# A change to a kernel

A Trainium2 kernel in Tile for eight cores. Each change is traced through the code before it is run; then its result is given, and at the end why.

## The inputs

From the reference program:

~~~python
D_MODEL = 1024
BATCH = 1
SEQ = 1024
DEPTH = 1
SB_HEADS = 16
SB_HEAD_DIM = 64
SB_WIDTH = SB_HEADS * SB_HEAD_DIM
SB_BLOCK = 128
GLA_HEADS = 4
GLA_KEY_WIDTH = D_MODEL // 2
GLA_VALUE_WIDTH = D_MODEL
GLA_DK = GLA_KEY_WIDTH // GLA_HEADS
GLA_DV = GLA_VALUE_WIDTH // GLA_HEADS
GLA_GATE_RANK = 16
GLA_GATE_TAU = 16.0
GLA_CHUNK = 64
D_FF = -(-8 * D_MODEL // (3 * 256)) * 256
RMS_EPS = 1e-6
IN_SIZES = (SB_WIDTH, SB_WIDTH, SB_WIDTH,
            GLA_KEY_WIDTH, GLA_KEY_WIDTH, GLA_VALUE_WIDTH, GLA_VALUE_WIDTH, GLA_GATE_RANK,
            D_MODEL, D_MODEL)
IN_WIDTH = sum(IN_SIZES)
kernel_name = "hybrid_stickbreak_gla_gated_block"
_drawn_inputs = setup_float32
def setup_float32(seed: int = 0) -> dict:
    key = jax.random.key(0)
    ks = jax.random.split(key, 16)
    f32 = jnp.float32
    nrm = lambda k, shape, fan_in: jax.random.normal(k, shape, f32) * (fan_in ** -0.5)
    gain = lambda k, shape: 1.0 + 0.02 * jax.random.normal(k, shape, f32)
    return {
        "x": jax.random.normal(ks[0], (BATCH, SEQ, D_MODEL), f32),
        "norm1_g": gain(ks[1], (DEPTH, D_MODEL)),
        "w_in": nrm(ks[2], (DEPTH, D_MODEL, IN_WIDTH), D_MODEL),
        "sb_q_norm_g": gain(ks[3], (DEPTH, SB_HEAD_DIM)),
        "sb_k_norm_g": gain(ks[4], (DEPTH, SB_HEAD_DIM)),
        "gla_gate_w2": nrm(ks[5], (DEPTH, GLA_GATE_RANK, GLA_KEY_WIDTH), GLA_GATE_RANK),
        "gla_gate_b": 0.1 * jax.random.normal(ks[6], (DEPTH, GLA_KEY_WIDTH), f32),
        "gla_out_norm_g": gain(ks[7], (DEPTH, GLA_DV)),
        "w_branch_sb": nrm(ks[8], (DEPTH, SB_WIDTH, D_MODEL), SB_WIDTH),
        "w_branch_gla": nrm(ks[9], (DEPTH, GLA_VALUE_WIDTH, D_MODEL), GLA_VALUE_WIDTH),
        "w_out": nrm(ks[10], (DEPTH, D_MODEL, D_MODEL), D_MODEL),
        "norm2_g": gain(ks[11], (DEPTH, D_MODEL)),
        "w_ffn_gate": nrm(ks[12], (DEPTH, D_MODEL, D_FF), D_MODEL),
        "w_ffn_up": nrm(ks[13], (DEPTH, D_MODEL, D_FF), D_MODEL),
        "w_ffn_down": nrm(ks[14], (DEPTH, D_FF, D_MODEL), D_FF),
    }
def setup_float32(seed=0):
    import zlib
    import numpy as np
    out = dict(_drawn_inputs(seed))
    spreads = {}
    factors = {'norm1_g': 3.243,
     'sb_q_norm_g': 22.578,
     'sb_k_norm_g': 29.11,
     'gla_gate_b': 3.792,
     'gla_out_norm_g': 8.0,
     'norm2_g': 11.349}
    for name, (base, spread) in spreads.items():
        noise = np.random.default_rng([zlib.crc32(name.encode()), seed]).standard_normal(out[name].shape)
        drawn = base * np.exp(spread * noise) if base else spread * noise
        out[name] = __import__('jax').numpy.asarray(drawn.astype(out[name].dtype))
    for name, factor in factors.items():
        out[name] = (out[name] * factor).astype(out[name].dtype)
    return out
def setup_inputs():
    return {k: jnp.asarray(v).astype(jnp.bfloat16) for k, v in setup_float32(0).items()}
~~~

## The kernel

This version passes the check below. Lines that stand in the diff are not repeated here, as marked.

~~~python
from contextlib import ExitStack
import concourse.bass as bass
from concourse import mybir
F32 = mybir.dt.float32
BF = mybir.dt.bfloat16
FP = mybir.dt.float16
AF = mybir.ActivationFunctionType
ALU = mybir.AluOpType
# ... lines 9 to 14 stand in the diff
def kernel(tc, ins, outs):
    nc = tc.nc
    out = outs[0]
    x = ins["x"][0]
    w_in = ins["w_in"][0].rearrange("(ko p) n -> p ko n", p=128)
    w_bsb = ins["w_branch_sb"][0].rearrange("(ko p) n -> p ko n", p=128)
    w_bgla = ins["w_branch_gla"][0].rearrange("(ko p) n -> p ko n", p=128)
    w_out = ins["w_out"][0].rearrange("(ko p) n -> p ko n", p=128)
    w_gate = ins["w_ffn_gate"][0].rearrange("(ko p) n -> p ko n", p=128)
    w_up = ins["w_ffn_up"][0].rearrange("(ko p) n -> p ko n", p=128)
    w_down = ins["w_ffn_down"][0].rearrange("(ko p) n -> p ko n", p=128)
    es = ExitStack()
    with es:
        pers = es.enter_context(tc.sbuf_pool(name="pers", bufs=1))
        big = es.enter_context(tc.sbuf_pool(name="big", bufs=1))
        KB = 1024
        ps = es.enter_context(tc.psum_pool(name="ps", bufs=1))
        def mm_ps():
            return ps.tile([128, 512], F32, name="mm", tag="mm", bufs=3)
        def z_ps():
            return ps.tile([128, 512], F32, name="z", tag="z", bufs=2)
        def tr_ps(dt):
            return ps.tile([128, 8, 128], dt, name="tr", tag="tr", bufs=2)
        def o_ps():
# ... lines 39 to 79 stand in the diff
        nc.scalar.dma_start(out=gb[:], in_=ins["gla_gate_b"][0].rearrange("(p o) -> p o", o=1))
        gqk = pers.tile([128, 2], BF, name="gqk")
        for j, nm in enumerate(("sb_q_norm_g", "sb_k_norm_g")):
# ... lines 83 to 88 stand in the diff
        S = p1.tile([128, 8, 128], BF, name="S")
        nc.vector.memset(S[:], 0.0)
        ngb = pers.tile([128, 1], F32, name="ngb")
        nc.vector.tensor_scalar(out=ngb[:], in0=gb[:], scalar1=-1.0, scalar2=None, op0=ALU.mult)
        gsc = pers.tile([128, 1], F32, name="gsc")
        nc.vector.tensor_tensor(out=gsc[:], in0=gqk[:, 0:1], in1=gqk[:, 1:2], op=ALU.mult)
        nc.vector.tensor_scalar(out=gsc[:], in0=gsc[:], scalar1=0.125, scalar2=None, op0=ALU.mult)
# ... lines 96 to 112 stand in the diff
                nc.tensor.transpose(tp[:, ko, :], xn[:, ko * 128:(ko + 1) * 128], ident_f[:])
            nc.vector.tensor_tensor(out=hT[:, :, b * 128:(b + 1) * 128], in0=tp[:],
# ... lines 115 to 126 stand in the diff
        lrT = p1.tile([16, 8, 128], BF, name="lrT")
        nc.vector.tensor_copy(out=lrT[:], in_=lrT_ps[0:16])
        sp = p1.tile([128, 8, 128], F32, name="sp", tag="d", bufs=3)
# ... lines 130 to 149 stand in the diff
            return p1.tile([128, 8, 128], BF, name="e", tag="e", bufs=2)
        def ref(blk, pos):
            v = cs[:].rearrange("p a b -> p (a b)").rearrange("p (n l) -> p n l", l=blk)
# ... lines 153 to 159 stand in the diff
            d = dtile()
            v, r = ref(blk, h - 1)
            eng.tensor_tensor(out=blkview(d, blk), in0=v, in1=r, op=ALU.subtract)
            e = etile()
            ev, dv = blkview(e, blk), blkview(d, blk)
            nc.scalar.activation(out=ev[:, :, 0:h], in_=dv[:, :, 0:h], func=AF.Exp, scale=1.0 / 16)
            nc.scalar.activation(out=ev[:, :, h:blk], in_=dv[:, :, h:blk], func=AF.Exp, scale=-1.0 / 16)
            kq = p1.tile([128, 8, 128], BF, name="kq%d" % blk)
            kv = blkview(kq, blk)
            nc.vector.tensor_tensor(out=kv[:, :, 0:h], in0=ev[:, :, 0:h], in1=blkview(kT, blk)[:, :, 0:h], op=ALU.mult)
            nc.vector.tensor_tensor(out=kv[:, :, h:blk], in0=ev[:, :, h:blk], in1=blkview(qT, blk)[:, :, h:blk], op=ALU.mult)
            kqs.append(kq)
        kq64, kq32 = kqs
        d = dtile()
        v, r = ref(32, 15)
        nc.vector.tensor_tensor(out=blkview(d, 32), in0=v, in1=r, op=ALU.subtract)
        nc.vector.tensor_scalar(out=flat(d), in0=flat(d), scalar1=1280.0, scalar2=-1280.0, op0=ALU.min, op1=ALU.max)
        kqD = []
        for src, sgn in ((kT, 1.0 / 16), (qT, -1.0 / 16)):
            e = etile()
            nc.scalar.activation(out=e[:], in_=d[:], func=AF.Exp, scale=sgn)
            t = p1.tile([128, 8, 128], BF, name="kqD", tag="kqD", bufs=2)
            nc.vector.tensor_tensor(out=t[:], in0=e[:], in1=src[:], op=ALU.mult)
            kqD.append(t)
        kD, qD = kqD
        e = etile()
        nc.scalar.activation(out=e[:], in_=cs[:], func=AF.Exp, scale=-1.0 / 16)
        qi = p1.tile([128, 8, 128], BF, name="qi")
        nc.vector.tensor_tensor(out=qi[:], in0=e[:], in1=qT[:], op=ALU.mult)
        d = dtile()
        v, r = ref(128, 127)
        nc.gpsimd.tensor_tensor(out=d[:], in0=v, in1=r, op=ALU.subtract)
        e = etile()
        nc.scalar.activation(out=e[:], in_=d[:], func=AF.Exp, scale=1.0 / 16)
        kl = p1.tile([128, 8, 128], BF, name="kl")
# ... lines 195 to 226 stand in the diff
                             start=True, stop=True)
        nc.vector.tensor_copy(out=S[0:64, :, 64:128], in_=s64[0:64, :].rearrange("p (c i) -> p c i", c=8))
        s32 = mm_ps()
        for c in range(8):
            for hh in range(2):
                o0 = 64 * hh
                nc.tensor.matmul(s32[o0:o0 + 32, c * 32:(c + 1) * 32], lhsT=kq32[:, c, o0:o0 + 32],
                                 rhs=kq32[:, c, o0 + 32:o0 + 64], start=True, stop=True)
        for hh in range(2):
            o0 = 64 * hh
            nc.vector.tensor_copy(out=S[o0:o0 + 32, :, o0 + 32:o0 + 64],
                                  in_=s32[o0:o0 + 32, 0:256].rearrange("p (c i) -> p c i", c=8))
        sD = mm_ps()
        for c in range(8):
            for b in range(4):
                nc.tensor.matmul(sD[32 * b:32 * b + 32, c * 32:(c + 1) * 32], lhsT=kD[:, c, 32 * b:32 * b + 32],
                                 rhs=qD[:, c, 32 * b:32 * b + 32], start=True, stop=True,
                                 tile_position=(0, 32 * b))
        for b in range(4):
            sl = slice(32 * b, 32 * b + 32)
            nc.vector.tensor_tensor(out=S[sl, :, sl], in0=sD[sl, 0:256].rearrange("p (c i) -> p c i", c=8),
                                    in1=dmask[sl].unsqueeze(1).to_broadcast([32, 8, 32]), op=ALU.mult)
        tp = tr_ps(BF)
        for c in range(8):
            nc.tensor.transpose(tp[:, c, :], kl[:, c, :], ident_b[:])
        klr = p1.tile([128, 8, 128], BF, name="klr")
        nc.vector.tensor_copy(out=klr[:], in_=tp[:])
        st = []
        prev = None
        for n in range(2):
            up = mm_ps()
            for c4 in range(4):
                c = 4 * n + c4
                if c < 7:
                    nc.tensor.matmul(up[:, c4 * 128:(c4 + 1) * 128], lhsT=klr[:, c, :], rhs=gvlr[c][:, 0:128],
                                     start=True, stop=True)
            for c4 in range(4):
                c = 4 * n + c4
                if c == 7:
                    continue
                cur = p1.tile([128, 128], F32, name="state", tag="state", bufs=2)
                u = up[:, c4 * 128:(c4 + 1) * 128]
                if prev is None:
                    nc.vector.tensor_copy(out=cur[:], in_=u)
                else:
                    nc.vector.scalar_tensor_tensor(out=cur[:], in0=prev[:], scalar=dec[:, c, :], in1=u,
                                                   op0=ALU.mult, op1=ALU.add)
                sb = p1.tile([128, 128], BF, name="stb", tag="stb", bufs=7)
# ... lines 275 to 281 stand in the diff
                c = 4 * n + c4
                dst = op[:, c4 * 128:(c4 + 1) * 128]
# ... lines 284 to 478 stand in the diff
                cc.wait_inc(recv, inc, acquire=[rx[:, n]])
            nc.sync.dma_start(out=out[0, :, sl].rearrange("(r p) f -> p r f", p=128), in_=rx[:, n])
~~~

## The check

Each version is built for the chip and then run in the instruction-level simulator with its race detector on. The run must end, and the outputs must be finite and agree with the reference within bounds. A version can fail by a data race, a semaphore race, a deadlock, NaN or inf, wrong values, a read of memory that it has not written, or a refusal by the build. The simulator fills memory that was never written with NaN and refuses most reads of bytes that still belong to an earlier tile. Tile gives a tile its slot at its first write; tiles of one tag take their slots in the order in which the code first writes them, while other ready work may be reordered; a deadlock over slots is found when the kernel is built.

## Change 1, to the kernel above

~~~diff
--- before.py
+++ after.py
@@ -9,6 +9,9 @@
 AX = mybir.AxisListType
 GROUPS = [list(range(8))]
 EPS = 1e-6
+CW = 51200 + 256
+HT = 34 * 1024 + 768
+SL = [70 * 1024, 86 * 1024, 102 * 1024]
 def input_shard_spec():
     four = ("core_a", "core_b")
     return {"gla_gate_w2": (None, None, four), "gla_gate_b": (None, four)}
@@ -39,41 +42,66 @@
             return ps.tile([128, 512], F32, name="ops", tag="ops", bufs=1)
         ph1 = ExitStack()
         p1 = ph1.enter_context(tc.sbuf_pool(name="p1", bufs=1))
+        def after(inst, prev):
+            tc.add_manual_dep(inst.ins, prev.ins.name,
+                              mybir.DependencyInfo(mybir.DependencyClass.NoSync, mybir.DependencyReason.DATA),
+                              reason="act tables")
         pid_s = nc.sync.partition_id()
         pid_g = nc.gpsimd.partition_id()
-        pid_v = nc.vector.partition_id()
+        pid_a = nc.scalar.partition_id()
         ident_f = pers.tile([128, 128], FP, name="ident_f")
         ident_b = pers.tile([128, 128], BF, name="ident_b")
+        ident_w = pers.tile([128, 128], F32, name="ident_w")
         ones = pers.tile([128, 128], F32, name="ones")
         nc.vector.memset(ones[:], 1.0)
-        for idt in (ident_f, ident_b):
+        for idt in (ident_f, ident_b, ident_w):
             nc.gpsimd.affine_select(out=idt[:], in_=ones[:], pattern=[[-1, 128]], compare_op=ALU.is_equal,
                                     fill=0.0, base=0, channel_multiplier=1)
-        nhalf = pers.tile([128, 8], F32, name="nhalf")
+        nhalf = pers.tile([128, 16], F32, name="nhalf")
         nc.vector.memset(nhalf[:], -0.5)
+        epst = pers.tile([128, 1], F32, name="epst")
+        nc.vector.memset(epst[:], EPS)
+        onesb = pers.tile([128, 1], BF, name="onesb")
+        nc.vector.memset(onesb[:], 1.0)
+        bones = pers.tile([128, 128], BF, name="bones")
+        nc.vector.memset(bones[:], 0.0)
+        for h in range(2):
+            nc.vector.memset(bones[64 * h:64 * h + 64, 64 * h:64 * h + 64], 1.0)
         dmask = pers.tile([128, 32], F32, name="dmask")
         for b in range(4):
             nc.gpsimd.affine_select(out=dmask[32 * b:32 * b + 32, :], in_=ones[32 * b:32 * b + 32, 0:32],
                                     pattern=[[1, 32]], compare_op=ALU.is_ge, fill=0.0, base=0,
                                     channel_multiplier=-1)
         xts = []
-        for b in range(8):
-            xt = big.tile([128, 1024], BF, name="xt%d" % b, offset=(29 + 2 * b) * KB)
+        def load_x(b):
+            xt = big.tile([128, 1024], BF, name="xt%d" % b, offset=2 * b * KB)
             nc.sync.dma_start(out=xt[:], in_=x[b * 128:(b + 1) * 128, :])
             xts.append(xt)
+        w_row = big.tile([128, 8, 400], BF, name="w_row", offset=CW)
+        w_t = [big.tile([128, 8, 128], BF, name="w_t%d" % j, offset=CW + 6400 + 2048 * j) for j in range(6)]
+        def col(dst, off):
+            nc.sync.dma_start(out=dst, in_=w_in[:, :, bass.ds(off, 128)])
+        load_x(0)
+        load_x(1)
         g1 = pers.tile([128, 8], BF, name="g1")
         nc.scalar.dma_start(out=g1[:], in_=ins["norm1_g"][0].rearrange("(ko p) -> p ko", p=128))
-        w_glr = big.tile([128, 8, 144], BF, name="w_glr", offset=0)
-        nc.gpsimd.dma_start(out=w_glr[:, :, 0:128], in_=w_in[:, :, bass.ds(pid_g * 128 + 4096, 128)])
-        nc.gpsimd.dma_start(out=w_glr[:, :, 128:144], in_=w_in[:, :, 6144:6160])
-        w_gqk = big.tile([128, 2, 8, 128], BF, name="w_gqk", offset=2304)
-        hd = pid_g // 2
-        nc.gpsimd.dma_start(out=w_gqk[:, 0], in_=w_in[:, :, bass.ds(hd * 128 + 3072, 128)])
-        nc.gpsimd.dma_start(out=w_gqk[:, 1], in_=w_in[:, :, bass.ds(hd * 128 + 3584, 128)])
-        w_qkv = big.tile([128, 8, 384], BF, name="w_qkv", offset=2304 + 4096)
-        for j in range(3):
-            nc.sync.dma_start(out=w_qkv[:, :, j * 128:(j + 1) * 128],
-                              in_=w_in[:, :, bass.ds(pid_s * 128 + 1024 * j, 128)])
+        nc.gpsimd.dma_start(out=w_row[:, :, 128:144], in_=w_in[:, :, 6144:6160])
+        col(w_row[:, :, 0:128], pid_s * 128 + 4096)
+        load_x(2)
+        load_x(3)
+        col(w_row[:, :, 144:272], pid_s * 128 + 5120)
+        load_x(4)
+        col(w_row[:, :, 272:400], pid_s * 128 + 2048)
+        for b in range(5, 8):
+            load_x(b)
+        hd = pid_s // 2
+        w_sk, w_sq, w_gk, w_gq, w_gs, w_gg = w_t
+        col(w_sk[:], pid_s * 128 + 1024)
+        col(w_sq[:], pid_s * 128)
+        col(w_gk[:], hd * 128 + 3584)
+        col(w_gq[:], hd * 128 + 3072)
+        col(w_gg[:], pid_s * 128 + 7184)
+        col(w_gs[:], pid_s * 128 + 6160)
         w2 = pers.tile([16, 128], BF, name="w2")
         nc.scalar.dma_start(out=w2[:], in_=ins["gla_gate_w2"][0])
         gb = pers.tile([128, 1], BF, name="gb")
@@ -83,6 +111,14 @@
             for h in range(2):
                 nc.scalar.dma_start(out=gqk[64 * h:64 * h + 64, j:j + 1],
                                     in_=ins[nm][0].rearrange("(p o) -> p o", o=1))
+        gout = pers.tile([128, 128], BF, name="gout")
+        half = pid_a % 2
+        nc.scalar.dma_start(out=gout[:], in_=ins["gla_out_norm_g"][0][bass.ds(half * 128, 128)].unsqueeze(0)
+                            .to_broadcast([128, 128]))
+        g2 = pers.tile([128, 8], BF, name="g2")
+        nc.scalar.dma_start(out=g2[:], in_=ins["norm2_g"][0].rearrange("(ko p) -> p ko", p=128))
+        xo = pers.tile([128, 1024], BF, name="xo")
+        nc.sync.dma_start(out=xo[:], in_=x[bass.ds(pid_s * 128, 128), :])
         rmask = p1.tile([128, 8, 128], BF, name="rmask")
         nc.vector.memset(rmask[:], 1.0)
         nc.vector.memset(rmask[:, :, 0:1], 0.0)
@@ -96,17 +132,15 @@
         def rsqrt_mean(dst, ssum, n, w):
             nc.vector.tensor_scalar(out=dst, in0=ssum, scalar1=1.0 / n, scalar2=EPS, op0=ALU.mult, op1=ALU.add)
             nc.gpsimd.tensor_tensor(out=dst, in0=dst, in1=nhalf[:, 0:w], op=ALU.pow)
-        hT = big.tile([128, 8, 1024], FP, name="hT", offset=13 * KB)
-        hO = pers.tile([128, 8, 128], FP, name="hO")
-        gvlr = []
-        lrT_ps = None
+        hT = big.tile([128, 8, 1024], FP, name="hT", offset=HT)
+        gvlr, rsv = [], []
         for b in range(8):
-            junk = big.tile([128, 1024], BF, name="junk", offset=(49 + 2 * (b % 2)) * KB)
+            junk = big.tile([128, 1024], BF, name="junk", offset=20 * KB)
             ss = p1.tile([128, 1], F32, name="ss", tag="ss", bufs=2)
             nc.scalar.activation(out=junk[:], in_=xts[b][:], func=AF.Square, accum_out=ss[:])
             rs = p1.tile([128, 1], F32, name="rs", tag="rs", bufs=2)
             rsqrt_mean(rs[:], ss[:], 1024, 1)
-            xn = big.tile([128, 1024], FP, name="xn", offset=(45 + 2 * (b % 2)) * KB)
+            xn = big.tile([128, 1024], FP, name="xn", offset=(16 + 2 * (b % 2)) * KB)
             nc.vector.tensor_scalar(out=xn[:], in0=xts[b][:], scalar1=rs[:], scalar2=None, op0=ALU.mult)
             tp = tr_ps(FP)
             for ko in range(8):
@@ -115,12 +149,11 @@
                                     in1=g1[:].unsqueeze(2).to_broadcast([128, 8, 128]), op=ALU.mult)
             pp = mm_ps()
             for ko in range(8):
-                nc.tensor.matmul(pp[:, 0:144], lhsT=hT[:, ko, b * 128:(b + 1) * 128], rhs=w_glr[:, ko, :],
+                nc.tensor.matmul(pp[:, 0:144], lhsT=hT[:, ko, b * 128:(b + 1) * 128], rhs=w_row[:, ko, 0:144],
                                  start=ko == 0, stop=ko == 7)
             gv = p1.tile([128, 144], BF, name="gvlr", tag="gvlr", bufs=8)
             nc.scalar.activation(out=gv[:], in_=pp[:, 0:144], func=AF.Copy)
             gvlr.append(gv)
-        nc.vector.tensor_copy(out=hO[:], in_=hT[:, :, bass.ds(pid_v * 128, 128)])
         lrT_ps = tr_ps(BF)
         for b in range(8):
             nc.tensor.transpose(lrT_ps[0:16, b, :], gvlr[b][:, 128:144], ident_b[:])
@@ -130,20 +163,64 @@
         for n in range(2):
             pp = mm_ps()
             nc.tensor.matmul(pp[:], lhsT=w2[:], rhs=lrT[:, 4 * n:4 * n + 4, :], start=True, stop=True)
-            nc.scalar.activation(out=sp[:, 4 * n:4 * n + 4, :], in_=pp[:], func=AF.Softplus, scale=-1.0, bias=ngb[:])
+            last_sp = nc.scalar.activation(out=sp[:, 4 * n:4 * n + 4, :], in_=pp[:], func=AF.Softplus, scale=-1.0,
+                                           bias=ngb[:])
         cs = p1.tile([128, 8, 128], F32, name="cs")
         flat = lambda t: t[:].rearrange("p a b -> p (a b)")
         nc.vector.tensor_tensor_scan(out=flat(cs), data0=flat(rmask), data1=flat(sp), initial=0.0,
                                      op0=ALU.mult, op1=ALU.add)
+        def t_proj(w, n):
+            pp = mm_ps()
+            for ko in range(8):
+                nc.tensor.matmul(pp[:], lhsT=w[:, ko, :], rhs=hT[:, ko, n * 512:(n + 1) * 512],
+                                 start=ko == 0, stop=ko == 7)
+            return pp
+        sqT = p1.tile([128, 8, 128], FP, name="sqT")
+        skT = p1.tile([128, 8, 128], FP, name="skT")
+        lns = []
+        for n in range(2):
+            pp = t_proj(w_sk, n)
+            sqk = p1.tile([128, 512], BF, name="sqk", tag="sqk", bufs=2)
+            nc.scalar.activation(out=sqk[:], in_=pp[:], func=AF.Square)
+            zz = z_ps()
+            nc.tensor.matmul(zz[:], lhsT=bones[:], rhs=sqk[:], start=True, stop=True)
+            ln = p1.tile([128, 512], F32, name="ln", tag="ln", bufs=2)
+            last_ln = nc.scalar.activation(out=ln[:], in_=zz[:], func=AF.Ln, scale=1.0 / 64, bias=epst[:])
+            after(last_ln, last_sp)
+            lns.append((pp, ln))
+        for n, (pp, ln) in enumerate(lns):
+            a = nc.scalar.activation(out=ln[:], in_=ln[:], func=AF.Exp, scale=-0.5)
+            after(a, last_ln)
+            nc.vector.scalar_tensor_tensor(out=skT[:, 4 * n:4 * n + 4, :], in0=pp[:], scalar=gsc[:], in1=ln[:],
+                                           op0=ALU.mult, op1=ALU.mult)
+        qs = o_ps()
+        for n in range(2):
+            pp = t_proj(w_sq, n)
+            sqk = p1.tile([128, 512], BF, name="sqk", tag="sqk", bufs=2)
+            nc.scalar.activation(out=sqk[:], in_=pp[:], func=AF.Square)
+            nc.vector.tensor_copy(out=sqT[:, 4 * n:4 * n + 4, :], in_=pp[:])
+            for b4 in range(4):
+                b = 4 * n + b4
+                nc.tensor.matmul(qs[:, 2 * b:2 * b + 2], lhsT=sqk[:, b4 * 128:(b4 + 1) * 128],
+                                 rhs=bones[:, 0:128:64], start=True, stop=True)
+        nrq = p1.tile([128, 16], F32, name="nrq")
+        rsqrt_mean(nrq[:], qs[:, 0:16], 64, 16)
+        nc.vector.tensor_scalar(out=nrq[:], in0=nrq[:], scalar1=-1.0, scalar2=None, op0=ALU.mult)
         qT = p1.tile([128, 8, 128], BF, name="qT")
         kT = p1.tile([128, 8, 128], BF, name="kT")
-        for dst, j, sc in ((qT, 0, 128.0 ** -0.5), (kT, 1, 1.0)):
+        for dst, w, sc in ((kT, w_gk, 1.0), (qT, w_gq, 128.0 ** -0.5)):
             for n in range(2):
-                pp = mm_ps()
-                for ko in range(8):
-                    nc.tensor.matmul(pp[:], lhsT=w_gqk[:, j, ko, :], rhs=hT[:, ko, n * 512:(n + 1) * 512],
-                                     start=ko == 0, stop=ko == 7)
+                pp = t_proj(w, n)
                 nc.scalar.activation(out=dst[:, 4 * n:4 * n + 4, :], in_=pp[:], func=AF.Copy, scale=sc)
+        rr = p1.tile([128, 8, 128], FP, name="rr")
+        sv = p1.tile([128, 8, 128], FP, name="sv")
+        for b in range(8):
+            pp = mm_ps()
+            for ko in range(8):
+                nc.tensor.matmul(pp[:, 0:256], lhsT=hT[:, ko, b * 128:(b + 1) * 128], rhs=w_row[:, ko, 144:400],
+                                 start=ko == 0, stop=ko == 7)
+            nc.scalar.activation(out=rr[:, b, :], in_=pp[:, 0:128], func=AF.Copy)
+            nc.vector.tensor_copy(out=sv[:, b, :], in_=pp[:, 128:256])
         def dtile():
             return p1.tile([128, 8, 128], F32, name="d", tag="d", bufs=3)
         def etile():
@@ -153,7 +230,6 @@
             return v, v[:, :, pos:pos + 1].to_broadcast([128, 1024 // blk, blk])
         def blkview(t, blk):
             return t[:].rearrange("p a b -> p (a b)").rearrange("p (n l) -> p n l", l=blk)
-        last_exp = None
         kqs = []
         for blk, eng in ((128, nc.gpsimd), (64, nc.vector)):
             h = blk // 2
@@ -195,32 +271,14 @@
         nc.vector.tensor_tensor(out=kl[:], in0=e[:], in1=kT[:], op=ALU.mult)
         dec = p1.tile([128, 8, 1], F32, name="dec")
         last_exp = nc.scalar.activation(out=dec[:], in_=cs[:, :, 127:128], func=AF.Exp, scale=-1.0 / 16)
-        sqT = p1.tile([128, 8, 128], FP, name="sqT")
-        skT = p1.tile([128, 8, 128], FP, name="skT")
-        sv = []
-        for b in range(8):
-            pp = mm_ps()
-            for ko in range(8):
-                nc.tensor.matmul(pp[:, 0:384], lhsT=hT[:, ko, b * 128:(b + 1) * 128], rhs=w_qkv[:, ko, :],
-                                 start=ko == 0, stop=ko == 7)
-            sq = p1.tile([128, 256], F32, name="sq", tag="sq", bufs=2)
-            nc.scalar.activation(out=sq[:], in_=pp[:, 0:256], func=AF.Square)
-            ss4 = p1.tile([128, 4], F32, name="ss4", tag="ss4", bufs=2)
-            nc.vector.tensor_reduce(out=ss4[:], in_=sq[:].rearrange("p (h d) -> p h d", h=4), axis=AX.X, op=ALU.add)
-            rs4 = p1.tile([128, 4], F32, name="rs4", tag="rs4", bufs=2)
-            rsqrt_mean(rs4[:], ss4[:], 64, 4)
-            qkn = p1.tile([128, 256], FP, name="qkn", tag="qkn", bufs=2)
-            nc.vector.tensor_tensor(out=qkn[:].rearrange("p (h d) -> p h d", h=4),
-                                    in0=pp[:, 0:256].rearrange("p (h d) -> p h d", h=4),
-                                    in1=rs4[:].unsqueeze(2).to_broadcast([128, 4, 64]), op=ALU.mult)
-            v = p1.tile([128, 128], FP, name="sv", tag="sv", bufs=8)
-            nc.scalar.activation(out=v[:], in_=pp[:, 256:384], func=AF.Copy)
-            sv.append(v)
-            tp = tr_ps(FP)
-            nc.tensor.transpose(tp[:, 0, :], qkn[:, 0:128], ident_f[:])
-            nc.tensor.transpose(tp[:, 1, :], qkn[:, 128:256], ident_f[:])
-            nc.scalar.activation(out=sqT[:, b, :], in_=tp[:, 0, :], func=AF.Copy)
-            nc.vector.tensor_scalar(out=skT[:, b, :], in0=tp[:, 1, :], scalar1=gsc[:], scalar2=None, op0=ALU.mult)
+        gsend = big.tile([128, 8, 2, 128], BF, name="gsend", offset=CW)
+        grecv = pers.tile([128, 8, 2, 128], BF, name="grecv")
+        for j, w in ((0, w_gg), (1, w_gs)):
+            for n in range(2):
+                pp = t_proj(w, n)
+                a = nc.scalar.activation(out=gsend[:, 4 * n:4 * n + 4, j, :],
+                                         in_=pp[:].rearrange("p (c i) -> p c i", c=4), func=AF.Sigmoid)
+                after(a, last_exp)
         s64 = mm_ps()
         for c in range(8):
             nc.tensor.matmul(s64[0:64, c * 64:(c + 1) * 64], lhsT=kq64[:, c, 0:64], rhs=kq64[:, c, 64:128],
@@ -275,7 +333,15 @@
                 nc.scalar.activation(out=sb[:], in_=cur[:], func=AF.Copy)
                 st.append(sb)
                 prev = cur
-        o_gla = pers.tile([128, 8, 128], BF, name="o_gla")
+        sg = p1.tile([128, 8, 128], FP, name="sg")
+        a = nc.scalar.activation(out=sg[:], in_=rr[:], func=AF.Sigmoid)
+        after(a, last_exp)
+        sr = p1.tile([128, 8, 128], F32, name="sr", tag="d", bufs=3)
+        nc.gpsimd.tensor_tensor(out=sr[:], in0=sg[:], in1=rr[:], op=ALU.mult)
+        nc.gpsimd.tensor_tensor(out=sr[:], in0=sr[:], in1=gout[:].unsqueeze(1).to_broadcast([128, 8, 128]), op=ALU.mult)
+        osend = big.tile([128, 8, 130], BF, name="osend", offset=CW + 4096)
+        og = pers.tile([128, 8, 130], BF, name="og")
+        ss8 = pers.tile([128, 8], F32, name="ss8")
         for n in range(2):
             op = mm_ps()
             for c4 in range(4):
@@ -284,195 +350,189 @@
                 nc.tensor.matmul(dst, lhsT=S[:, c, :], rhs=gvlr[c][:, 0:128], start=True, stop=c == 0)
                 if c > 0:
                     nc.tensor.matmul(dst, lhsT=qi[:, c, :], rhs=st[c - 1][:], start=False, stop=True)
-            nc.scalar.activation(out=o_gla[:, 4 * n:4 * n + 4, :], in_=op[:], func=AF.Copy)
-        og = pers.tile([128, 8, 128], BF, name="og")
-        def all_to_all(dst, src):
+            cl = slice(4 * n, 4 * n + 4)
+            osq = p1.tile([128, 4, 128], BF, name="osq", tag="sqk", bufs=2)
+            opv = op[:].rearrange("p (c i) -> p c i", c=4)
+            nc.scalar.activation(out=osq[:], in_=opv, func=AF.Square)
+            nc.vector.tensor_tensor(out=osend[:, cl, 0:128], in0=opv, in1=sr[:, cl, :], op=ALU.mult)
+            nc.vector.tensor_reduce(out=ss8[:, cl], in_=osq[:], axis=AX.X, op=ALU.add)
+        nc.vector.tensor_copy(out=osend[:, :, 128], in_=ss8[:])
+        nc.vector.tensor_tensor(out=osend[:, :, 129], in0=ss8[:], in1=osend[:, :, 128], op=ALU.subtract)
+        def all_to_all(dst, src, pat="R p S f -> S p R f"):
             with tc.collective(replica_groups=GROUPS, shared_outs=[dst[:]], sems=1) as cc:
                 (recv,) = cc.sems
-                inc = cc.remote_dma_broadcast_einops(dst[:], src[:], remote_sem=recv, rearrange="R p S f -> S p R f")
+                inc = cc.remote_dma_broadcast_einops(dst[:], src[:], remote_sem=recv, rearrange=pat)
                 cc.wait_inc(recv, inc, acquire=[dst[:]])
-        all_to_all(og, o_gla)
+        all_to_all(og, osend)
         oT = pers.tile([128, 8, 128], FP, name="oT")
-        for i in (1, 3, 5, 7, 6, 4, 2, 0):
+        cnt = 0
+        for idx, i in enumerate((1, 3, 5, 7, 6, 4, 2, 0)):
             W = 128 * (i + 1)
+            nbs = [big.tile([128, 1024], F32, name="nb", offset=4 * ((cnt + h) % 3) * KB) for h in range(2)]
+            for c0 in range(0, W, 512):
+                wc = min(512, W - c0)
+                zs = [z_ps(), z_ps()]
+                for h in range(2):
+                    hp = slice(64 * h, 64 * h + 64)
+                    nc.tensor.matmul(zs[h][:, 0:wc], lhsT=sqT[hp, i, :],
+                                     rhs=skT[hp, c0 // 128:(c0 + wc) // 128, :], start=True, stop=True)
+                for h in range(2):
+                    a = nc.scalar.activation(out=nbs[h][:, c0:c0 + wc], in_=zs[h][:, 0:wc], func=AF.Sigmoid,
+                                             scale=nrq[:, 2 * i + h:2 * i + h + 1])
+                    after(a, last_exp)
             wTs = []
             for h in range(2):
-                hp = slice(64 * h, 64 * h + 64)
-                nb = big.tile([128, 1024], F32, name="nb", offset=(29 + 4 * h) * KB)
-                for c0 in range(0, W, 512):
-                    wc = min(512, W - c0)
-                    z = z_ps()
-                    nc.tensor.matmul(z[:, 0:wc], lhsT=sqT[hp, i, :],
-                                     rhs=skT[hp, c0 // 128:(c0 + wc) // 128, :], start=True, stop=True)
-                    a = nc.scalar.activation(out=nb[:, c0:c0 + wc], in_=z[:, 0:wc], func=AF.Sigmoid, scale=-1.0)
-                    if last_exp is not None:
-                        tc.add_manual_dep(a.ins, last_exp.ins.name,
-                                          mybir.DependencyInfo(mybir.DependencyClass.NoSync, mybir.DependencyReason.DATA),
-                                          reason="act tables")
+                nb = nbs[h]
                 nc.gpsimd.affine_select(out=nb[:, W - 128:W], in_=nb[:, W - 128:W], pattern=[[-1, 128]],
                                         compare_op=ALU.is_gt, fill=1.0, base=0, channel_multiplier=1)
-                P = big.tile([128, 1025], F32, name="P", offset=37 * KB + h * 4128)
+                P = big.tile([128, 1025], F32, name="P", offset=22 * KB + 4128 * (cnt % 3))
                 nc.vector.memset(P[:, W:W + 1], 1.0)
                 rev = nb[:, 0:W][:, ::-1]
                 nc.vector.tensor_tensor_scan(out=P[:, 0:W][:, ::-1], data0=rev, data1=rev, initial=1.0,
                                              op0=ALU.mult, op1=ALU.min)
-                w = big.tile([128, 1024], FP, name="w", offset=(46 + 2 * h) * KB)
+                w = big.tile([128, 1024], FP, name="w", offset=(12 + 2 * (cnt % 2)) * KB)
                 nc.gpsimd.tensor_tensor(out=w[:, 0:W], in0=P[:, 1:W + 1], in1=P[:, 0:W], op=ALU.subtract)
                 tp = tr_ps(FP)
                 for j in range(i + 1):
                     nc.tensor.transpose(tp[:, j, :], w[:, j * 128:(j + 1) * 128], ident_f[:])
-                wT = big.tile([128, 8, 128], FP, name="wT", offset=(50 + 2 * h) * KB)
+                wT = big.tile([128, 8, 128], FP, name="wT", offset=(16 + 2 * (cnt % 3)) * KB)
                 nc.scalar.activation(out=wT[:, 0:i + 1, :], in_=tp[:, 0:i + 1, :], func=AF.Copy)
                 wTs.append(wT)
+                cnt += 1
             op = o_ps()
             for j in range(i + 1):
                 for h in range(2):
-                    nc.tensor.matmul(op[64 * h:64 * h + 64, 0:128], lhsT=sv[j][:, 64 * h:64 * h + 64],
+                    nc.tensor.matmul(op[64 * h:64 * h + 64, 0:128], lhsT=sv[:, j, 64 * h:64 * h + 64],
                                      rhs=wTs[h][:, j, :], start=j == 0, stop=j == i)
             nc.scalar.activation(out=oT[:, i, :], in_=op[:, 0:128], func=AF.Copy)
-        RING = [54, 70, 86, 102]
+            if idx == 3:
+                all_to_all(grecv, gsend, "R p S j f -> S p R j f")
         def load(ap, off, nk=8, nn=1024):
-            t = big.tile([128, 8192], BF, name="wr", offset=off * KB)
+            t = big.tile([128, 8192], BF, name="wr", offset=off)
             v = t[:].rearrange("p (k n) -> p k n", k=nk)
             nc.sync.dma_start(out=v, in_=ap)
             return v
-        gout = pers.tile([128, 256], BF, name="gout")
-        nc.scalar.dma_start(out=gout[:], in_=ins["gla_out_norm_g"][0].unsqueeze(0).to_broadcast([128, 256]))
-        def row_mm(lhs, wv, n):
+        wbg = load(w_bgla, SL[0])
+        wbs = load(w_bsb, SL[1])
+        wo = load(w_out, SL[2])
+        def t_mm(wv, rhs, n):
             pp = mm_ps()
-            for ko in range(8):
-                nc.tensor.matmul(pp[:], lhsT=lhs[:, ko, :], rhs=wv[:, ko, n * 512:(n + 1) * 512],
-                                 start=ko == 0, stop=ko == 7)
-            return pp
-        wr = load(w_in[:, :, 5120:6144], RING[0])
-        sr = pers.tile([128, 1024], BF, name="sr")
-        for n in range(2):
-            pp = row_mm(hO, wr, n)
-            sg = pers.tile([128, 512], F32, name="sg", tag="sg", bufs=1)
-            nc.scalar.activation(out=sg[:], in_=pp[:], func=AF.Sigmoid)
-            nc.vector.tensor_tensor(out=sg[:], in0=sg[:], in1=pp[:], op=ALU.mult)
-            nc.gpsimd.tensor_tensor(out=sr[:, n * 512:(n + 1) * 512].rearrange("p (h d) -> p h d", h=2),
-                                    in0=sg[:].rearrange("p (h d) -> p h d", h=2),
-                                    in1=gout[:].unsqueeze(1).to_broadcast([128, 2, 256]), op=ALU.mult)
-        sgs = pers.tile([128, 1024], BF, name="sgs")
-        sgg = pers.tile([128, 1024], BF, name="sgg")
-        for dst, off, slot in ((sgg, 7184, 1), (sgs, 6160, 2)):
-            wv = load(w_in[:, :, off:off + 1024], RING[slot])
-            for n in range(2):
-                pp = row_mm(hO, wv, n)
-                nc.scalar.activation(out=dst[:, n * 512:(n + 1) * 512], in_=pp[:], func=AF.Sigmoid)
-        wbg = load(w_bgla, RING[3])
+            for q in range(4):
+                c0 = n * 512 + q * 128
+                for ko in range(8):
+                    nc.tensor.matmul(pp[:, q * 128:(q + 1) * 128], lhsT=wv[:, ko, c0:c0 + 128], rhs=rhs[:, ko, :],
+                                     start=ko == 0, stop=ko == 7)
+            return pp, pp[:].rearrange("p (c i) -> p c i", c=4)
+        xT = pers.tile([128, 8, 128], BF, name="xT")
+        tp = tr_ps(BF)
+        for ko in range(8):
+            nc.tensor.transpose(tp[:, ko, :], xo[:, ko * 128:(ko + 1) * 128], ident_b[:])
+        nc.vector.tensor_copy(out=xT[:], in_=tp[:])
         sq4 = pers.tile([128, 4], F32, name="sq4")
-        ogv = og[:].rearrange("p r f -> p (r f)")
-        for h in range(4):
-            junk2 = pers.tile([128, 256], BF, name="junk2", tag="junk2", bufs=2)
-            nc.scalar.activation(out=junk2[:], in_=ogv[:, h * 256:(h + 1) * 256], func=AF.Square,
-                                 accum_out=sq4[:, h:h + 1])
+        nc.vector.tensor_reduce(out=sq4[:], in_=og[:, :, 128:130].rearrange("p (h a) c -> p h a c", a=2),
+                                axis=AX.XY, op=ALU.add)
         rg = pers.tile([128, 4], F32, name="rg")
         rsqrt_mean(rg[:], sq4[:], 256, 4)
-        ogn = pers.tile([128, 1024], BF, name="ogn")
+        ogn = pers.tile([128, 8, 128], BF, name="ogn")
         for h in range(4):
-            sl = slice(h * 256, (h + 1) * 256)
-            nc.vector.scalar_tensor_tensor(out=ogn[:, sl], in0=ogv[:, sl], scalar=rg[:, h:h + 1], in1=sr[:, sl],
-                                           op0=ALU.mult, op1=ALU.mult)
-        def transpose8(dst, src, idt, dt):
-            tp = tr_ps(dt)
-            for ko in range(8):
-                nc.tensor.transpose(tp[:, ko, :], src[:, ko * 128:(ko + 1) * 128], idt[:])
-            nc.vector.tensor_copy(out=dst[:, 0:4, :], in_=tp[:, 0:4, :])
-            nc.scalar.activation(out=dst[:, 4:8, :], in_=tp[:, 4:8, :], func=AF.Copy)
+            sl = slice(2 * h, 2 * h + 2)
+            nc.vector.tensor_scalar(out=ogn[:, sl, :], in0=og[:, sl, 0:128], scalar1=rg[:, h:h + 1], scalar2=None,
+                                    op0=ALU.mult)
         ogT = pers.tile([128, 8, 128], BF, name="ogT")
-        transpose8(ogT, ogn, ident_b, BF)
-        t1 = pers.tile([128, 1024], BF, name="t1")
-        for n in range(2):
-            pp = row_mm(ogT, wbg, n)
-            nc.vector.tensor_tensor(out=t1[:, n * 512:(n + 1) * 512], in0=sgg[:, n * 512:(n + 1) * 512], in1=pp[:],
-                                    op=ALU.mult)
+        tp = tr_ps(BF)
+        for ko in range(8):
+            nc.tensor.transpose(tp[:, ko, :], ogn[:, ko, :], ident_b[:])
+        nc.vector.tensor_copy(out=ogT[:], in_=tp[:])
         oall = pers.tile([128, 8, 128], FP, name="oall")
         all_to_all(oall, oT)
-        wbs = load(w_bsb, 13)
-        wo = load(w_out, RING[0])
+        t1 = pers.tile([128, 8, 128], BF, name="t1")
+        for n in range(2):
+            cl = slice(4 * n, 4 * n + 4)
+            pp, pv = t_mm(wbg, ogT, n)
+            nc.vector.tensor_tensor(out=t1[:, cl, :], in0=pv, in1=grecv[:, cl, 0, :], op=ALU.mult)
         ph1.close()
         p2 = es.enter_context(tc.sbuf_pool(name="p2", bufs=1, reuse_waits="tile"))
-        xo = p2.tile([128, 1024], BF, name="xo")
-        nc.scalar.dma_start(out=xo[:], in_=x[bass.ds(nc.scalar.partition_id() * 128, 128), :])
-        g2 = p2.tile([128, 1024], BF, name="g2")
-        nc.scalar.dma_start(out=g2[:], in_=ins["norm2_g"][0].unsqueeze(0).to_broadcast([128, 1024]))
-        m = p2.tile([128, 1024], BF, name="m")
-        for n in range(2):
-            sl = slice(n * 512, (n + 1) * 512)
-            pp = row_mm(oall, wbs, n)
-            mt = p2.tile([128, 512], F32, name="mt", tag="mt", bufs=2)
-            nc.vector.tensor_tensor(out=mt[:], in0=sgs[:, sl], in1=pp[:], op=ALU.mult)
-            nc.vector.tensor_tensor(out=m[:, sl], in0=mt[:], in1=t1[:, sl], op=ALU.add)
         mT = p2.tile([128, 8, 128], BF, name="mT")
-        transpose8(mT, m, ident_b, BF)
-        x2 = p2.tile([128, 1024], F32, name="x2")
-        ssx = p2.tile([128, 2], F32, name="ssx")
-        for n in range(2):
-            sl = slice(n * 512, (n + 1) * 512)
-            pp = row_mm(mT, wo, n)
-            nc.vector.tensor_tensor(out=x2[:, sl], in0=xo[:, sl], in1=pp[:], op=ALU.add)
-            jk = p2.tile([128, 512], BF, name="jk", tag="jk", bufs=2)
-            nc.scalar.activation(out=jk[:], in_=x2[:, sl], func=AF.Square, accum_out=ssx[:, n:n + 1])
-        ss2 = p2.tile([128, 1], F32, name="ss2")
-        nc.vector.tensor_tensor(out=ss2[:], in0=ssx[:, 0:1], in1=ssx[:, 1:2], op=ALU.add)
+        for n in range(2):
+            cl = slice(4 * n, 4 * n + 4)
+            pp, pv = t_mm(wbs, oall, n)
+            mt = p2.tile([128, 4, 128], F32, name="mt", tag="mt", bufs=2)
+            nc.vector.tensor_tensor(out=mt[:], in0=pv, in1=grecv[:, cl, 1, :], op=ALU.mult)
+            nc.vector.tensor_tensor(out=mT[:, cl, :], in0=mt[:], in1=t1[:, cl, :], op=ALU.add)
+        x2g = p2.tile([128, 8, 128], BF, name="x2g")
+        x2h = p2.tile([128, 8, 128], FP, name="x2h")
+        x2q = p2.tile([128, 8, 128], BF, name="x2q")
+        for n in range(2):
+            cl = slice(4 * n, 4 * n + 4)
+            pp, pv = t_mm(wo, mT, n)
+            x2 = p2.tile([128, 4, 128], F32, name="x2", tag="x2", bufs=2)
+            nc.vector.tensor_tensor(out=x2[:], in0=pv, in1=xT[:, cl, :], op=ALU.add)
+            nc.vector.tensor_tensor(out=x2g[:, cl, :], in0=x2[:],
+                                    in1=g2[:, cl].unsqueeze(2).to_broadcast([128, 4, 128]), op=ALU.mult)
+            nc.scalar.activation(out=x2q[:, cl, :], in_=x2[:], func=AF.Square)
+            nc.gpsimd.tensor_copy(out=x2h[:, cl, :], in_=x2[:])
+        s2 = o_ps()
+        for ko in range(8):
+            nc.tensor.matmul(s2[:, 0:1], lhsT=x2q[:, ko, :], rhs=onesb[:], start=ko == 0, stop=ko == 7)
         rs2 = p2.tile([128, 1], F32, name="rs2")
-        rsqrt_mean(rs2[:], ss2[:], 1024, 1)
-        h2 = p2.tile([128, 1024], BF, name="h2")
-        for n in range(2):
-            sl = slice(n * 512, (n + 1) * 512)
-            nc.vector.scalar_tensor_tensor(out=h2[:, sl], in0=x2[:, sl], scalar=rs2[:], in1=g2[:, sl],
-                                           op0=ALU.mult, op1=ALU.mult)
-        h2T = p2.tile([128, 8, 128], BF, name="h2T")
-        transpose8(h2T, h2, ident_b, BF)
+        rsqrt_mean(rs2[:], s2[:, 0:1], 1024, 1)
+        dg = p2.tile([128, 128], F32, name="dg")
+        nc.vector.tensor_scalar(out=dg[:], in0=ident_w[:], scalar1=rs2[:], scalar2=None, op0=ALU.mult)
+        R_ps = o_ps()
+        nc.tensor.matmul(R_ps[:, 0:128], lhsT=ones[:], rhs=dg[:], start=True, stop=True)
+        R = p2.tile([128, 128], F32, name="R")
+        nc.vector.tensor_copy(out=R[:], in_=R_ps[:, 0:128])
         chunks = [(n * 512, 512) for n in range(5)] + [(2560, 256)]
-        loaded = {}
-        GU = [RING[1], RING[2], RING[3], 29, None, 0]
+        GU = [HT, CW, 0, 16 * KB, SL[0], HT]
         def load_gu(n):
             f0, fw = chunks[n]
-            if n == 4:
-                t = p2.tile([128, 2, 8, fw], BF, name="gu4")
-            else:
-                t = big.tile([128, 2, 8, fw], BF, name="gu%d" % n, offset=GU[n] * KB)
+            t = big.tile([128, 2, 8, fw], BF, name="gu%d" % n, offset=GU[n])
             for j, wsrc in enumerate((w_gate, w_up)):
-                nc.sync.dma_start(out=t[:, j, :, 0:fw], in_=wsrc[:, :, f0:f0 + fw])
+                nc.sync.dma_start(out=t[:, j], in_=wsrc[:, :, f0:f0 + fw])
             return t
         def load_d(n):
             if n == 0:
                 t = p2.tile([128, 22, 256], BF, name="wd0")
             else:
-                t = big.tile([128, 22, 256], BF, name="wd%d" % n, offset=RING[n - 1] * KB)
+                t = big.tile([128, 22, 256], BF, name="wd%d" % n, offset=[0, SL[1], SL[2], CW][n])
             nc.sync.dma_start(out=t[:], in_=w_down[:, :, n * 256:(n + 1) * 256])
             return t
-        gus = [load_gu(n) for n in range(6)]
-        wds = [load_d(0), load_d(1)]
+        gus = [load_gu(n) for n in range(5)]
+        wds = [load_d(n) for n in range(3)]
         aT = p2.tile([128, 22, 128], BF, name="aT")
         for n, (f0, fw) in enumerate(chunks):
+            k = fw // 128
             gp, upp = mm_ps(), mm_ps()
             for j, pp in ((0, gp), (1, upp)):
-                for ko in range(8):
-                    nc.tensor.matmul(pp[:, 0:fw], lhsT=h2T[:, ko, :], rhs=gus[n][:, j, ko, 0:fw],
-                                     start=ko == 0, stop=ko == 7)
-            sl_ = p2.tile([128, 512], F32, name="silu", tag="silu", bufs=2)
-            nc.scalar.activation(out=sl_[:, 0:fw], in_=gp[:, 0:fw], func=AF.Silu)
-            a = p2.tile([128, 512], BF, name="a", tag="a", bufs=2)
-            nc.vector.tensor_tensor(out=a[:, 0:fw], in0=sl_[:, 0:fw], in1=upp[:, 0:fw], op=ALU.mult)
-            tp = tr_ps(BF)
-            k = fw // 128
-            for j in range(k):
-                nc.tensor.transpose(tp[:, j, :], a[:, j * 128:(j + 1) * 128], ident_b[:])
-            nc.vector.tensor_copy(out=aT[:, 4 * n:4 * n + k, :], in_=tp[:, 0:k, :])
-            if n < 2:
-                wds.append(load_d(n + 2))
+                for q in range(k):
+                    for ko in range(8):
+                        nc.tensor.matmul(pp[:, q * 128:(q + 1) * 128], lhsT=gus[n][:, j, ko, q * 128:(q + 1) * 128],
+                                         rhs=x2g[:, ko, :], start=ko == 0, stop=ko == 7)
+            if n == 0:
+                gus.append(load_gu(5))
+            if n == 1:
+                wds.append(load_d(3))
+            Rb = R[:].unsqueeze(1).to_broadcast([128, k, 128])
+            gr = p2.tile([128, 4, 128], F32, name="gr", tag="gr", bufs=2)
+            nc.vector.tensor_tensor(out=gr[:, 0:k], in0=gp[:, 0:fw].rearrange("p (c i) -> p c i", c=k), in1=Rb,
+                                    op=ALU.mult)
+            sl_ = p2.tile([128, 4, 128], F32, name="silu", tag="silu", bufs=2)
+            nc.scalar.activation(out=sl_[:, 0:k], in_=gr[:, 0:k], func=AF.Silu)
+            ur = p2.tile([128, 4, 128], F32, name="ur", tag="ur", bufs=2)
+            nc.vector.tensor_tensor(out=ur[:, 0:k], in0=upp[:, 0:fw].rearrange("p (c i) -> p c i", c=k), in1=Rb,
+                                    op=ALU.mult)
+            nc.vector.tensor_tensor(out=aT[:, 4 * n:4 * n + k, :], in0=sl_[:, 0:k], in1=ur[:, 0:k], op=ALU.mult)
         fin = p2.tile([128, 1024], BF, name="fin")
-        rx = big.tile([128, 4, 8, 256], BF, name="rx", offset=RING[3] * KB)
+        rx = big.tile([128, 4, 8, 256], BF, name="rx", offset=0)
         for n in range(4):
             sl = slice(n * 256, (n + 1) * 256)
             yp = z_ps()
+            for j in range(2):
+                nc.tensor.matmul(yp[:, j * 128:(j + 1) * 128], lhsT=x2h[:, 2 * n + j, :], rhs=ident_f[:], start=True,
+                                 stop=False)
             for k2 in range(22):
-                nc.tensor.matmul(yp[:, 0:256], lhsT=aT[:, k2, :], rhs=wds[n][:, k2, :], start=k2 == 0, stop=k2 == 21)
-            nc.vector.tensor_tensor(out=fin[:, sl], in0=x2[:, sl], in1=yp[:, 0:256], op=ALU.add)
+                nc.tensor.matmul(yp[:, 0:256], lhsT=aT[:, k2, :], rhs=wds[n][:, k2, :], start=False, stop=k2 == 21)
+            nc.vector.tensor_copy(out=fin[:, sl], in_=yp[:, 0:256])
             with tc.collective(replica_groups=GROUPS, shared_outs=[rx[:, n]], sems=1) as cc:
                 (recv,) = cc.sems
                 inc = cc.remote_dma_broadcast_einops(rx[:, n], fin[:, sl], remote_sem=recv, repeat="R p f -> S p R f")
~~~

### Trace

**1. Hunks, in order.**
- Constants `CW` = 51456, `HT` = 35584, `SL` = 71680, 88064, 104448.
- Setup: helper `after`; new tiles `ident_w`, `epst`, `onesb`, `bones`; `nhalf` widened to 16; `xt` at 0 to 16 KB; `w_row` at `CW`; six `w_t` at `CW + 6400 + 2048*j`.
- Early loads of `gout`, `g2`, `xo`.
- Norm loop: `hT` at `HT`, `junk` at 20 KB, `xn` at 16/18 KB, and `w_row[:, ko, 0:144]` as rhs.
- Transposed projections `skT`, `sqT`, `kT`, `qT`; row projection `rr`, `sv` from `w_row[:, ko, 144:400]`.
- Gates `gsend` (at `CW`) and `grecv`.
- GLA output: `sr`, `osend` (at `CW + 4096`), `ss8`, 130-column `og`.
- Stick-breaking: three `nb` slots, three `P`, two `w`, three `wT`.
- Transposed tail: `t_mm`, `x2g`, `x2h`, `R`, new `GU` and `load_d` offsets, `yp` seeded through `ident_f`.

**2. Byte map of `big` while the norm loop runs.**
- `xt`: eight of 2048 bytes, 0 to 16384.
- `xn`: 2048 bytes each at 16384 and 18432, ending at 20480. `junk`: 20480 to 22528.
- `hT`: `[128, 8, 1024]` in fp16 is 8·1024·2 = 16384 bytes, from 35584 to 51968.
- `w_row`: `[128, 8, 400]` in bf16 is 6400 bytes, from 51456 to 57856.
- `w_t`: 57856 + 6·2048 = 70144, under `SL[0]` = 71680.

All are disjoint except one pair. `hT` ends at 51968 and `w_row` begins at 51456, so they share 512 bytes per partition.

**3. Is the count right?** `HT = 34 * 1024 + 768` is 34816 + 768 = 35584. `CW = 51200 + 256` is 51456. The gap is 15872 bytes and `hT` needs 16384. The shared bytes are the last 512 of `hT`, that is ko = 7, columns 768 to 1023, which blocks b = 6 and 7 write. In `w_row` they are ko = 0, columns 0 to 255: all of the GLA value weights of that ko, the gate-rank weights and 112 of the r columns. The overlap is real.

**4. Can the two lifetimes be apart?** First writes come in code order: `w_row` by the DMA `w_row[:, :, 128:144]` and by `col(w_row[:, :, 0:128], ...)`, both before the loop. `hT` is first written at b = 0 by `nc.vector.tensor_tensor(out=hT[:, :, b * 128:(b + 1) * 128], in0=tp[:]`.

The readers of `w_row` come later. At b = 0 the matmul has `lhsT=hT[:, ko, b * 128:(b + 1) * 128], rhs=w_row[:, ko, 0:144]`. After the key and query projections comes `rhs=w_row[:, ko, 144:400]`, again with `hT` as lhsT. So `w_row` is released only after matmuls that read `hT`.

At b = 0, then, `hT` must take bytes 35584 to 51968. Of these, 51456 to 51968 belong to `w_row`, and the write must wait for the release of `w_row`. That release waits for the `rr`/`sv` matmuls, which wait for `hT` to be written. The cycle is closed, whatever order other ready work takes.

**5. Does anything loosen the cycle?** A slot is taken for the whole tile at its first write, so it does not help that blocks 0 to 5 avoid the shared bytes. No second copy of `w_row` exists, and no printed line reads its last column before `hT` is written. If the placement were not enforced, b = 6 would overwrite weights that its own matmul then reads, and the fault would be a read of another tile's bytes or wrong values. Under the stated slot rule the build meets the cycle first.

**6. Do the other uses of `HT` and `CW` cycle?** `gus[0]` at 35584 is 2·8·512·2 = 16384 bytes and reaches 51968; `gus[1]` at 51456 overlaps it too. Here `gus[0]` is released by the n = 0 matmuls, which need nothing from `gus[1]`. On the sync queue n = 0 needs none of `gus[2]` and the later loads. This overlap only serializes. `gus[5]` follows n = 0 and `wds[3]` at `CW` follows n = 1.

**7. Stick-breaking offsets.** The last `P` starts at 22528 + 2·4128 = 30784 and is 4100 bytes, ending at 34884, below `HT`. `nb` covers 0 to 12 KB, `w` 12 to 16 KB, `wT` 16 to 22 KB. `cnt` + h gives slots 0,1 then 2,0 then 1,2, and each reused slot's reader comes earlier in the code. No cycle is seen.

**8. PSUM slots.** In the key loop `lns` holds two `mm` tiles and three exist. `zz` uses tag `z`, and `qs` takes the single `ops` bank, read by `rsqrt_mean` through VectorE before any later `o_ps`. GpSimd reads only `dst` and `nhalf`, both in SBUF, so no GpSimd operand is in PSUM.

**9. The seed of `yp`.** The two matmuls on `yp[:, j * 128:(j + 1) * 128]` both have `start=True`. The Trainium skill's PSUM page states that such a matmul clears the written bits of the whole 2 KiB bank over the quadrants it writes. With j = 0 the bits of columns 0 to 127 are set; j = 1 clears them and sets 128 to 255. Then k2 = 0, `start=False` on columns 0 to 255, overwrites columns 0 to 127 and adds only to the others. The residual in `x2h` is lost in half of each 256-column piece. This is a second fault.

**10. Same question for the other groups.** `t_mm` finishes all eight ko of one q before the next `start=True`, as do `gp` and `upp`. In the GLA `op`, each c4 pair closes before the next. In the stick-breaking `op`, heads use partitions 0 to 63 and 64 to 127, which are different quadrants. These stand.

**11. Weighing.** Two faults are found. The fault of step 9 needs a run to show. The 512 bytes shared by `hT` and `w_row` tie a first write to a release that depends on it, on every schedule, and a slot deadlock shows at build time. The forecast is a deadlock; a refused read or wrong values would follow only if the placement did not wait.

Verdict before the run: it deadlocks (chance of passing: 2 in 100).

### Result

The version deadlocked.

~~~text
concourse.bass_interp.DeadlockException: Deadlock detected!
Tile P_955 (needed by I-956, InstMemset from kernel.py::389) is waiting for a slot of tag 'offset=22528 bytes=4128 bufs=1 align_bytes=32' of pool 'big' (bufs=1); all of that tag's slots are held by P_900.
Tile P_994 (needed by I-995, InstMemset from kernel.py::389) is waiting for a slot of tag 'offset=26656 bytes=4128 bufs=1 align_bytes=32' of pool 'big' (bufs=1); all of that tag's slots are held by P_913.
Tile P_1011 (needed by I-1012, InstMemset from kernel.py::389) is waiting for a slot of tag 'offset=30784 bytes=4128 bufs=1 align_bytes=32' of pool 'big' (bufs=1); all of that tag's slots are held by P_940.
Tile hT_195 (needed by I-213, InstTensorTensor from kernel.py::148) is waiting for a slot of tag 'offset=35584 bytes=16384 bufs=1 align_bytes=32' of pool 'big' (bufs=1); live tiles on the bytes of that tag's free slots: w_row_135.
Tile tr_262 (needed by I-263, InstMatmult from kernel.py::147) is waiting for a slot of tag 'tr' (without tag= or offset=, a tile's tag is its name) of pool 'ps' (bufs=2); all of that tag's slots are held by tr_204, tr_233.
Tile xn_318 (needed by I-319, InstTensorScalarPtr from kernel.py::144) is waiting for a slot of tag 'offset=16384 bytes=2048 bufs=1 align_bytes=32' of pool 'big' (bufs=1); all of that tag's slots are held by xn_260.
Tile xn_347 (needed by I-348, InstTensorScalarPtr from kernel.py::144) is waiting for a slot of tag 'offset=18432 bytes=2048 bufs=1 align_bytes=32' of pool 'big' (bufs=1); all of that tag's slots are held by xn_289.
Tile rs_373 (needed by I-374, InstTensorScalarPtr from kernel.py::133) is waiting for a slot of tag 'rs' (without tag= or offset=, a tile's tag is its name) of pool 'p1' (bufs=2); all of that tag's slots are held by rs_315, rs_344.
[cut]
~~~

## Trying a fix

Steps 2 to 5 found this: `hT_195` waits at offset=35584 bytes=16384, with `w_row_135` live there; `HT` set it off. The tr, xn and rs lines follow from it; the message is cut. `HT` must be 512 lower, above the `P` slots. Step 9's seed is mended too.

~~~diff
--- before.py
+++ after.py
@@ -11,5 +11,5 @@
 EPS = 1e-6
 CW = 51200 + 256
-HT = 34 * 1024 + 768
+HT = 34 * 1024 + 256
 SL = [70 * 1024, 86 * 1024, 102 * 1024]
 def input_shard_spec():
@@ -528,9 +528,10 @@
             sl = slice(n * 256, (n + 1) * 256)
             yp = z_ps()
-            for j in range(2):
-                nc.tensor.matmul(yp[:, j * 128:(j + 1) * 128], lhsT=x2h[:, 2 * n + j, :], rhs=ident_f[:], start=True,
-                                 stop=False)
             for k2 in range(22):
-                nc.tensor.matmul(yp[:, 0:256], lhsT=aT[:, k2, :], rhs=wds[n][:, k2, :], start=False, stop=k2 == 21)
+                nc.tensor.matmul(yp[:, 0:256], lhsT=aT[:, k2, :], rhs=wds[n][:, k2, :], start=k2 == 0, stop=k2 == 21)
+                if k2 == 0:
+                    for j in range(2):
+                        nc.tensor.matmul(yp[:, j * 128:(j + 1) * 128], lhsT=x2h[:, 2 * n + j, :], rhs=ident_f[:],
+                                         start=False, stop=False)
             nc.vector.tensor_copy(out=fin[:, sl], in_=yp[:, 0:256])
             with tc.collective(replica_groups=GROUPS, shared_outs=[rx[:, n]], sems=1) as cc:
~~~

`hT` now covers 35072 to 51456, exactly up to `CW`, and the last `P` slot ends at 30784 + 4128 = 34912, so both sides are clear. In `yp` one `start=True` covers all 256 columns, and both residual matmuls add to it before the last product. No space is added. The remaining risk is a later fault in the rewritten tail or in the left-out lines that the deadlock hid; it is moderate. Chance of passing: 84 in 100.

The patched version passed the check.

The run confirms that the slot cycle is gone; the patched version was not run on a chip. The patch cures the fault and gives up nothing of the change. The `yp` hunk was not tested alone, so it is not proven. "`HT` must be 512 lower" is too strict: 512 to 672 lower clears both neighbours, and `CW` raised by 512 also fits, since `w_t` would end at 70656, below 71680.

## Why change 1 failed

A tile takes its whole slot at its first write and cannot while a live tile holds any of the bytes; the section on the check and the message give the rule. Before the change `w_glr`, `w_gqk` and `w_qkv` ended at 12544, and `hT` ran from 13312 to 29696, where the `xt` tiles began, so none of these three lay under it. The `yp` hunk has no part in the deadlock.

On a chip. The build stops while the instructions are being ordered, so no program exists and nothing reaches a chip.

The trace in hindsight. The forecast was right, by the right cause. Steps 2 to 5 decided it, and they hold.

The result settles the alternative that step 5 left open: placement is enforced, and a first write waits for the bytes of a live tile rather than overwriting them. The second fault of step 9 was never run, because the build stopped first. The patched version lacks it, and no run shows what it alone would have done. The patched version keeps the `P`, `nb`, `w` and `wT` offsets of step 7 and the PSUM tags of step 8, so its pass supports both steps.

To carry over. When a change places tiles by hand at byte offsets, compute each tile's end from shape and dtype against the next tile's start, and where two overlap, check whether any use of the earlier one needs the later one, directly or through other work.
